# A change to a kernel

A Trainium2 kernel in raw Bass. Each change is traced through the code before it is run; then its result is given, and at the end why.

## The inputs

From the reference program:

~~~python
D_MODEL = 1024
BATCH = 1
SEQ = 1024
DEPTH = 2
DEC_BATCH = 8
DEC_SEQ = 4
PAST_LEN = 8192
PAGE_SIZE = 128
N_MIXERS = 2
BRANCH = D_MODEL
HEAD_DIM = 128
N_HEADS = BRANCH // HEAD_DIM
HEAD_DK = HEAD_DIM
HEAD_DV = HEAD_DIM
CONV_W = 3
HGRN_CHUNK = 64
N_CONV_LAYERS = (DEPTH + 1) // 2
N_HGRN_LAYERS = DEPTH // 2
RMS_EPS = 1e-6
LOG_F_FLOOR = -20.0
kernel_name = "hybrid_shortconv_hgrn2_decode_step"
_drawn_inputs = setup_inputs
def setup_inputs(seed: int = 0) -> dict:
    key = jax.random.key(seed)
    ks = jax.random.split(key, 11)
    E = BRANCH
    return {
        "x_prompt": jax.random.normal(ks[0], (BATCH, SEQ, D_MODEL), jnp.float32),
        "x_sample": jax.random.normal(ks[1], (DEC_BATCH, DEC_SEQ, D_MODEL), jnp.float32),
        "state_conv": jax.random.normal(ks[2], (N_CONV_LAYERS, DEC_BATCH, CONV_W - 1, E), jnp.float32),
        "state_hgrn": 0.5 * jax.random.normal(ks[3], (N_HGRN_LAYERS, DEC_BATCH, N_HEADS, HEAD_DK, HEAD_DV), jnp.float32),
        "norm_pre": 1.0 + 0.05 * jax.random.normal(ks[4], (DEPTH, D_MODEL), jnp.float32),
        "w_in": jax.random.normal(ks[5], (DEPTH, D_MODEL, 4 * E), jnp.float32) * D_MODEL ** -0.5,
        "conv_w": jax.random.normal(ks[6], (N_CONV_LAYERS, CONV_W, E), jnp.float32) * CONV_W ** -0.5,
        "hgrn_lb_logits": 0.5 * jax.random.normal(ks[7], (N_HGRN_LAYERS, E), jnp.float32),
        "hgrn_onorm": 1.0 + 0.05 * jax.random.normal(ks[8], (N_HGRN_LAYERS, HEAD_DV), jnp.float32),
        "w_out": jax.random.normal(ks[9], (DEPTH, E, D_MODEL), jnp.float32) * E ** -0.5,
        "norm_post": 1.0 + 0.05 * jax.random.normal(ks[10], (DEPTH, D_MODEL), jnp.float32),
    }
def setup_inputs(seed=0):
    import zlib
    import numpy as np
    out = dict(_drawn_inputs(seed))
    spreads = {}
    factors = {}
    for name, (base, spread) in spreads.items():
        noise = np.random.default_rng([zlib.crc32(name.encode()), seed]).standard_normal(out[name].shape)
        drawn = base * np.exp(spread * noise) if base else spread * noise
        out[name] = __import__('jax').numpy.asarray(drawn.astype(out[name].dtype))
    for name, factor in factors.items():
        out[name] = (out[name] * factor).astype(out[name].dtype)
    return out
~~~

## The kernel

This version passes the check below. Parts that the changes do not touch are left out, as marked.

~~~python
from contextlib import ExitStack
import concourse.bass as bass
from concourse import mybir
F32 = mybir.dt.float32
F32R = mybir.dt.float32r
U8 = mybir.dt.uint8
ALU = mybir.AluOpType
ACT = mybir.ActivationFunctionType
AX = mybir.AxisListType
P = 128
HP = P // 2
D = 1024
KT = D // P
NP = 1024
NB, NS = 8, 4
NSAMP = NB * NS
T = NP + NSAMP
CH = T // 3
NCH = 3
CK = NP // P
# ... lines 21 to 34 left out
class Events:
    def __init__(self, sem, names):
        self.sem, self.names = sem, list(names)
        self.index = {n: k for k, n in enumerate(self.names)}
        self.cursor = 0
    def now(self, name):
        assert self.names[self.cursor % len(self.names)] == name, (name, self.names[self.cursor % len(self.names)])
        self.cursor += 1
        return self.sem
    def many(self, *names):
        for n in names:
            self.now(n)
        return self.sem, len(names)
    def at(self, round_, name):
        return round_ * len(self.names) + self.index[name] + 1
def build(nc, x_prompt, x_sample, state_conv, state_hgrn, norm_pre, w_in, conv_w, lb_logits, onorm,
          w_out, norm_post, y_prompt, y_sample, conv_p, conv_s, hgrn_p, hgrn_s):
    ctx = ExitStack()
    with ctx:
        def sb(name, shape, dt=F32):
            return ctx.enter_context(nc.sbuf_tensor(name, shape, dt))
        def sem(name):
            return ctx.enter_context(nc.semaphore(name))
# ... lines 58 to 83 left out
        ident = sb("ident", [P, P])
# ... lines 85 to 138 left out
        r_kt = pl.take((CK + 1) * P)
        r_K = pl.take(T)
        r_Q, r_f, r_q, r_kr, r_vr, r_g = [pl.take(T) for _ in range(6)]
        r_vt = pl.take((CK + 1) * P)
# ... lines 143 to 146 left out
        r_tt = sb("r_tt", [P, T // 2])
        r_qb = sb("r_qb", [P, NB * (NSAMP + NS)])
        os_at = nc.sbuf_base
        r_os = sb("r_os", [P, P])
        STK = 3 * NSAMP
        k_stk = r_os
        v_stk = nc.alloc_sbuf_tensor_at("v_stacked", [P, P], F32R, offset=os_at)
        kv_stk = nc.alloc_sbuf_tensor_at("kv_stacked", [P, (CK + 1) * P], F32R, offset=arena_at + 4 * CK * P)
        r_as = sb("r_as", [NSAMP, NSAMP])
# ... lines 156 to 162 left out
        o_t = rows_at(5 * D + 224 + T)
        o_g = rows_at(8 * T + 64)
        o_tr = [rows_at(8 * T + 64 + (1 + i) * D) for i in range(2)]
        assert 8 * T + 64 + 3 * D <= ARENA
        y_smp = [rows_at(5 * D), o_tr[0]]
        STAGE_AT = (5 * D + 224 + T + D, 8 * T + 64 + 2 * D)
        stage = [nc.alloc_sbuf_tensor_at(f"sample_stage{i}", [P, 2 * KT * NSAMP], F32R, offset=arena_at + 4 * at)
                 for i, at in enumerate(STAGE_AT)]
        def o_part(i, half):
            rows = (wraw[:, 0].rearrange("p k c -> p (k c)"), wraw[:, 1].rearrange("p k c -> p (k c)"), r_q, r_vr)[i]
            return rows[:, half * HALF:(half + 1) * HALF]
        bank = [ctx.enter_context(nc.psum_tensor(f"bank{i}", [P, 512], F32)) for i in range(8)]
        x1_dram = nc.dram_tensor("x1_scratch", (T, D), F32, kind="Internal").ap()
# ... lines 176 to 181 left out
        pool_ev = Events(sem("pool_ev"), ["id0", "id"] + [f"m{m}{s}" for m in MASKED for s in "abc"]
                         + [f"b{g}{s}" for g in range(3) for s in "abc"]
                         + ["d0", "d1", "d2", "e0", "e1", "e2", "qb0", "as0"])
        S_AN = Events(sem("start_act_norm"), ["sq", "sd"])
        S_AT = Events(sem("start_act_split"), ["hi"])
        S_DN = Events(sem("start_dve_norm"), ["rs", "xn"])
        S_DT = Events(sem("start_dve_split"), ["ta", "tb"])
        S_LO = Events(sem("start_dve_lo"), ["lo"])
        T_DVE = Events(sem("sums_dve"), ["t1", "t3", "t2", "l7", "l6", "l5", "t4", "l4"])
        T_ACT = Events(sem("sums_act"), ["h5", "h7", "h6", "h4"])
        S_PE = Events(sem("start_pe"), ["ta", "tb"])
        eps_set = sem("eps_set")
        K_PE, K_DVE, K_ACT = sem("const_pe"), sem("const_dve"), sem("const_act")
        F_ACT = Events(sem("first_act"), [f"g{q}" for q in range(NQ)])
        F_DVE = Events(sem("first_dve"), ["st", "cw", "a0", "a1", "a2", "last", "o"])
        W_HI = Events(sem("block_hi"), PRODUCTS)
        W_LO = Events(sem("block_lo"), ["s3", "s1", "m1", "m2", "s2", "s4", "m6", "m7", "m5", "m4", "m3"])
        M_PE = Events(sem("block_product"), [f"{m}{q}" for m in PRODUCTS for q in range(2)])
        C_ACT = Events(sem("conv_act"), [f"{s}{side}{q}" for side in "ab" for s in ("m1", "u2", "m7") for q in range(2)]
                       + ["g1", "g0"])
        PAIR = [f"c{x}{{}}{q}" for x in ("11", "22", "21") for q in range(2)]
        C_DVE = Events(sem("conv_dve"), [n.format("a") for n in PAIR] + ["u0", "u10", "u11", "st", "cw", "a0", "a1", "a2", "last"]
                       + [n.format("b") for n in PAIR[0:2]] + ["acc0"] + [n.format("b") for n in PAIR[2:]])
        O_DVE = Events(sem("conv_out_dve"), ["acc10", "acc11", "oz", "o"])
# ... lines 206 to 208 left out
        A_PO = Events(sem("out_act"), ["s0", "s1", "sd1", "sq", "sd2"])
        V_PO = Events(sem("out_dve"), ["t0", "ms", "t1", "rs", "x1", "rs2", "xn"])
        P_TR = Events(sem("turn_pe"), ["ta", "tb"])
        V_TR = Events(sem("turn_dve"), ["ga", "gb", "lo"])
        A_TR = Events(sem("turn_act"), ["hi"])
        A_P2 = Events(sem("out2_act"), ["s0", "s1", "sd1"])
        V_P2 = Events(sem("out2_dve"), ["t0", "ms", "t1", "rs", "x"])
        first_half_x = sem("first_half_x")
        S_ACT = Events(sem("sample_low_act"), ["l0", "l1"])
        S_STG = Events(sem("sample_stage_act"), ["hi", "lo"])
        S_SUM = Events(sem("sample_sum_dve"), ["y0", "y1"])
        V_Y = Events(sem("out2_sum"), ["y0", "y1"])
        q_sig, z_sig = sem("q_sig"), sem("z_sig")
        PR = Events(sem("rec_pe"), ["vt", "dg", "kst", "L8", "L16", "os", "us", "L32", "L64",
                                    "kt", "u", "o0", "o1"])
        VR = Events(sem("rec_dve"), ["lb", "v3", "qc", "k", "fa", "f", "tt", "g4", "g3", "ri", "i3", "i2", "i1", "kq",
                                     "vl", "vs", "u2", "am", "as", "w4", "u4", "qb", "k3c", "kl", "w8", "c8", "u8", "w16", "c16", "u16", "w32", "c32", "u32", "ss",
                                     "sn0", "snew", "w64", "c64", "u64"]
                    + [f"s{c}" for c in range(CK)] + ["r0", "r1", "rs", "rss", "on0", "on1", "ons"])
        AR = Events(sem("rec_act"), ["gc", "vh", "vt", "kts", "os", "sqs", "kt", "sq0", "sq1", "sd", "sds"])
        pool_rec, pool_one, am_zero = sem("rec_pool"), sem("gate_ones"), sem("am_zero")
        E_ACT = Events(sem("last_head_act"), ["fa", "k", "qc"])
        ot_done, o_rdy, o_hi, o_lo = sem("ot_done"), sem("o_rdy"), sem("o_hi"), sem("o_lo")
        s0_in, s0_out, sp_out = sem("s0_in"), sem("s0_out"), sem("sp_out")
        g_in = sem("norm_post_in")
        xr_in = [sem(f"residual_in{i}") for i in range(3)]
        stored = [sem(f"rows_stored{i}") for i in range(3)]
        cout = sem("conv_out")
        NW1 = 4
        NW2, NW3 = NW1 + KT, NW1 + 5 * KT
        LOADED = 2 * (KT - 1)
# ... lines 240 to 253 left out
        def rows_of(i):
            return P if i < CK else NSAMP
# ... lines 256 to 366 left out
        def _(pool):
            pool.memset(ident[:, :], 0.0).then_inc(pool_ev.now("id0"), 1)
# ... lines 369 to 403 left out
            def spread_v(h):
# ... lines 405 to 409 left out
                pool.wait_ge(VR.sem, VR.at(h, "kq"))
                pool.memset(r_am, 0.0).then_inc(am_zero, 1)
                pool.wait_ge(VR.sem, VR.at(h, "vs"))
# ... lines 413 to 419 left out
        def _(pe):
            pe.wait_ge(pool_ev.sem, pool_ev.at(0, "id"))
            pe.wait_ge(vec_in, 5 * 16)
            nc.tensor.transpose(bank[7][:, 0:65], st_vec[0:65, :], ident[0:65, 0:65]).then_inc(K_PE, 1)
# ... lines 424 to 494 left out
            def pair_products(j, side, first=False):
# ... lines 496 to 529 left out
                block_product(p, "m5", X, False, lambda q: pe.wait_ge(C_ACT.sem, C_ACT.at(j - 1, f"u2{s}{q}")))
# ... lines 531 to 539 left out
            pe.wait_ge(C_DVE.sem, C_DVE.at(KT - 2, "last"))
# ... lines 541 to 566 left out
            def products(k, halves_, w, src, i, start, stop):
                r = rows_of(i)
                if i == TT - 1:
                    return sample_products(k, halves_, w, src, 0 if src is o0 else 1, start, stop)
# ... lines 571 to 577 left out
            def turn_rows(i):
# ... lines 579 to 582 left out
                for half, name in enumerate(("ta", "tb")):
                    for k in range(4):
                        kk = half * 4 + k
                        mm = nc.tensor.transpose(bank[6 + half][:, k * P:k * P + r],
                                                 o_n[i % 2][0:r, kk * P:(kk + 1) * P], ident[0:r, 0:r])
# ... lines 588 to 610 left out
            for i in range(3, TT):
                pe.wait_ge(V_PO.sem, V_PO.at(i - 3, "t1"))
                for k in range(KT):
# ... lines 614 to 617 left out
                    elif i == TT - 1 and k < 2:
# ... lines 619 to 622 left out
            def tokens(c, n=P):
                return slice(c * P, c * P + n)
            def level(h, m):
                b = bank[3 + LEVELS.index(m) % 2]
                if m >= 32:
                    for i in range(NP // (2 * m)):
                        at = 2 * i * m
                        mm = nc.tensor.matmul(b[0:m, i * m:(i + 1) * m], r_K[:, at:at + m], r_Q[:, at + m:at + 2 * m],
                                              start=True, stop=True)
                else:
                    for i in range(2 * CK):
                        at, rows = i * HP, slice(i % 2 * HP, (i % 2 + 1) * HP)
                        rhs = r_Q[:, at:at + HP].rearrange("p (b two r) -> p b two r", two=2, r=m)[:, :, 1, :]
                        mm = nc.tensor.matmul(b[rows, i * HP // 2:(i + 1) * HP // 2].rearrange("p (b r) -> p b r", r=m),
                                              r_K[:, at:at + HP], rhs, start=True, stop=True)
                mm.then_inc(PR.now(f"L{m}"), 1)
# ... lines 639 to 661 stand in the diff
                        nc.tensor.matmul(bank[3 + i // CK][rows, i % CK * HP:(i % CK + 1) * HP], r_K[:, at:at + HP],
                                         r_Q[:, at:at + HP], start=True, stop=True)
                    nc.tensor.matmul(bank[7][0:NSAMP, 0:NSAMP], r_K[:, NP:], r_Q[:, NP:], start=True,
                                     stop=True).then_inc(PR.now("dg"), 1)
                elif s == 5:
                    pe.wait_ge(VR.sem, VR.at(h, "k3c"))
                    nc.tensor.transpose(bank[7][0:STK, 0:P], k_stk[:, 0:STK], ident[:, :]).then_inc(PR.now("kst"), 1)
                    level(h, 8)
                elif s == 6:
                    pe.wait_ge(VR.sem, VR.at(h, "w8"))
                    level(h, 16)
                    pe.wait_ge(AR.sem, AR.at(h, "kts"))
                    pe.wait_ge(VR.sem, VR.at(h, "kl"))
                    pe.wait_ge(s0_in, h * 16 + 16)
                    for b in range(NB):
                        nc.tensor.matmul(bank[7][0:NSAMP, 0:P], r_qb[:, b * NSAMP:(b + 1) * NSAMP], r_s[:, tokens(b)],
                                         start=(b == 0), stop=False)
                    mm = nc.tensor.matmul(bank[7][0:NSAMP, 0:P], r_as[0:NSAMP, :], r_vt[0:NSAMP, CK * P:],
                                          start=False, stop=True)
                    mm.then_inc(PR.now("os"), 1)
                    pe.wait_ge(AR.sem, AR.at(h, "vt"))
                    for half in range(2):
                        mm = nc.tensor.matmul(bank[5 + half][:, :], kv_stk[0:STK, CK * P:],
                                              kv_stk[0:STK, half * 512:(half + 1) * 512], start=True, stop=True)
                    mm.then_inc(PR.now("us"), 1)
                elif s == MID:
                    pe.wait_ge(VR.sem, VR.at(h, "w16"))
                    level(h, 32)
                elif s == 7:
                    pe.wait_ge(VR.sem, VR.at(h, "w32"))
                    level(h, 64)
                elif s == 8:
                    pe.wait_ge(VR.sem, VR.at(h, "w64"))
                    for c in range(CK):
                        mm = nc.tensor.transpose(bank[5 + c // 4][:, tokens(c % 4)], r_K[:, tokens(c)], ident[:, :])
                    mm.then_inc(PR.now("kt"), 1)
                elif s == 9:
                    pe.wait_ge(AR.sem, AR.at(h, "kt"))
                    for c in range(CK):
                        mm = nc.tensor.matmul(bank[5 + c // 4][:, tokens(c % 4)], r_kt[:, tokens(c)], r_vt[:, tokens(c)],
                                              start=True, stop=True)
                    mm.then_inc(PR.now("u"), 1)
                elif s == 10:
                    pe.wait_ge(VR.sem, VR.at(h, f"s{CK - 1}"))
                    for c in range(CK):
                        dst = bank[3 + c // 4][:, tokens(c % 4)]
                        mm = nc.tensor.matmul(dst, r_am[:, tokens(c)], r_vt[:, tokens(c)], start=True, stop=(c == 0))
                        if c:
                            mm = nc.tensor.matmul(dst, r_Q[:, tokens(c)], r_s[:, tokens(c - 1)], start=False, stop=True)
                        if c % 4 == 3:
                            mm.then_inc(PR.now(f"o{c // 4}"), 1)
# ... lines 713 to 724 left out
            def iteration(j, last):
                base = NW2 - 1 + 4 * j
                for t in range(4):
                    runs = list(tile(base + t, (1 + t) % 2, bank_use(base + t)))
                    for c in range(NCH):
                        runs[c](mid=(lambda: rec(j - 1, MID, last)) if 3 * t + c == 7 else None)
                        rec(j - 1, 3 * t + c, last)
# ... lines 732 to 757 left out
            for s in range(12):
                if s < 2:
                    runs[s]()
                if s == 4:
                    pe.wait_ge(AR.sem, AR.at(KT - 1, "vt"))
                    keep_pace(5, 8)
                if s == 7:
                    rec(KT - 1, MID, KT - 2)
                    pe.wait_ge(VR.sem, VR.at(KT - 1, "c16"))
                    keep_pace(4, 8)
                if s == 8:
                    pe.wait_ge(VR.sem, VR.at(KT - 1, "c32"))
# ... lines 770 to 779 left out
            for n, i in enumerate(ORDER2):
# ... lines 781 to 784 left out
                elif n == 1:
                    pe.wait_ge(o_rdy, KT)
# ... lines 787 to 800 left out
        def _(act):
            A = nc.scalar.activation
            def split_hi(s, half, used, dst=None):
                act.wait_ge(w_in_s[s], (half + LOADED) * 16)
                act.wait_ge(proj_done, used)
                A(wsplit[:, s, 0] if dst is None else dst, wraw[:, s], ACT.Copy).then_inc(w_hi, 1)
            def normalise(i):
# ... lines 808 to 814 left out
                A(small[0:r, 16 + i:17 + i], small[0:r, i:i + 1], ACT.Sqrt, bias=eps[0:r, :],
                  scale=1.0 / D).then_inc(S_AN.now("sd"), 1)
            def first_hi(t):
# ... lines 818 to 820 left out
                A(wsplit[:, t % 2, 0], wraw[:, t % 2], ACT.Copy).then_inc(w_hi, 1)
# ... lines 822 to 857 left out
            def sums_hi(name, event, dst):
# ... lines 859 to 862 left out
                A(B_OP[dst][0], h_raw[:, kk * KH:(kk + 1) * KH, tt * HT:(tt + 1) * HT],
                  ACT.Copy).then_inc(T_ACT.now(name), 1)
            def block_hi(p, name, first=False):
# ... lines 866 to 877 left out
                A(w_block(name)[0], A_RAW[name], ACT.Copy).then_inc(W_HI.now(name), 1)
# ... lines 879 to 890 left out
            def move(j, what, s, banks, product, dst, guard):
                p = 2 * j - 2 + "ab".index(s)
                for q in range(2):
# ... lines 894 to 896 left out
                    A(dst[:, q * QT:(q + 1) * QT], bank[banks[q]][:, 0:QT], ACT.Copy).then_inc(C_ACT.now(f"{what}{s}{q}"), 1)
            def conv_pair(j, side, first=False, last=False):
# ... lines 899 to 942 left out
                if side:
                    act.wait_ge(C_DVE.sem, C_DVE.at(j - 1, "c22b1"))
                    A(o_raw[:, bass.ds(j * T + HT, HT)], c_gate[:, HT:], ACT.Sigmoid).then_inc(C_ACT.now("g1"), 1)
                if following:
                    block_hi(p + 1, "m4")
                if side:
                    act.wait_ge(C_DVE.sem, C_DVE.at(j - 1, "c21b1"))
                    A(o_raw[:, bass.ds(j * T, HT)], c_gate[:, 0:HT], ACT.Sigmoid).then_inc(C_ACT.now("g0"), 1)
            def conv_o_hi(k):
# ... lines 952 to 956 left out
                A(planes(reg_a)[0][:, k], o_raw[:, k * T:(k + 1) * T], ACT.Copy).then_inc(oc_hi, 1)
            def out_hi(k):
# ... lines 959 to 961 left out
                A(wout_tile(reg_b, k)[0].rearrange("p (k c) -> p k c", k=KT), wraw[:, n % 2], ACT.Copy).then_inc(w_hi, 1)
# ... lines 963 to 973 left out
            for half in range(2):
                act.wait_ge(tail_pe, 2)
                A(c_last18[0:18, half * 512:(half + 1) * 512], bank[6 + half][0:18, :], ACT.Copy).then_inc(tail_act, 1)
# ... lines 977 to 983 left out
            def stage_sample(layer):
                for i, src in enumerate(planes((reg_a, reg_b)[layer])):
                    A(stage[layer][:, :].rearrange("p (k s t) -> p k s t", k=KT, s=2)[:, :, i], src[:, :, NP:],
                      ACT.Copy).then_inc(S_STG.now(("hi", "lo")[i]), 1)
            def sample_low(layer, b):
                for half in range(2):
                    A(y_smp[layer][0:NSAMP, half * HALF:(half + 1) * HALF], bank[b + half][NSAMP:2 * NSAMP, :],
                      ACT.Copy).then_inc(S_ACT.now(f"l{half}"), 1)
# ... lines 992 to 1003 left out
            def turned_hi(i):
                r = rows_of(i)
                act.wait_ge(V_TR.sem, V_TR.at(i, "gb"))
                A(planes(reg_a)[0][:, :, i * P:i * P + r], o_tr[i % 2].rearrange("p (k t) -> p k t", k=KT)[:, :, 0:r],
                  ACT.Copy).then_inc(A_TR.now("hi"), 1)
            def evac(kind, c, done, h):
                act.wait_ge(proj_done, done)
                src = bank[c][:, 0:CH]
                cols = slice(c * CH, (c + 1) * CH)
                if kind == "q":
                    if h is not None and c == 0:
                        act.wait_ge(VR.sem, VR.at(h, "qc"))
                    A(r_q[:, cols], src, ACT.Sigmoid).then_inc(q_sig, 1)
                elif kind == "z":
                    A(r_g[:, cols], src, ACT.Sigmoid).then_inc(z_sig, 1)
                elif kind == "v":
                    A(r_vr[:, cols], src, ACT.Copy).then_inc(bank_free[c], 1)
# ... lines 1021 to 1027 left out
            for i in range(TT):
                r = rows_of(i)
                act.wait_ge(V_PO.sem, V_PO.at(i, "ms"))
                root(i, "ms", "sd", r).then_inc(A_PO.now("sd1"), 1)
# ... lines 1032 to 1049 left out
            def turn_hi(h):
                act.wait_ge(o_rdy, h + 1)
                A(reg_b[:, bass.ds(h * 2 * T, T)], r_o, ACT.Copy).then_inc(o_hi, 1)
            states = r_s.rearrange("p (b v) -> p b v", b=NB)
            def rec(h, s, last):
                if s == 0:
                    if last is not None:
                        act.wait_ge(ot_done, last + 1)
                    act.wait_ge(VR.sem, VR.at(h, "tt"))
                    gates = r_f.rearrange("p (b n) -> p b n", n=B8)
                    two = r_tt[:, :].rearrange("p (b n) -> p b n", n=B4)
                    for dst, n, src in ((r_gk, 2, gates[:, :, 3]), (r_gk, 1, two[:, :, 1]),
                                        (r_gq, 4, gates[:, :, 4]), (r_gq, 5, two[:, :, 2])):
                        ins = A(dst.rearrange("p (b n) -> p b n", n=B8)[:, :, n], src, ACT.Copy)
                    ins.then_inc(AR.now("gc"), 1)
                elif s == 1:
                    if last is None:
                        act.wait_ge(V_TR.sem, V_TR.at(TT - 1, "lo"))
                    else:
                        act.wait_ge(sp_out, h * 16)
                    act.dma_start(states, state_hgrn[0, :, bass.ds(h, 1)].rearrange("b h k v -> k (b h) v")).then_inc(s0_in, 16)
                    act.wait_ge(PR.sem, PR.at(h, "vt"))
                    A(v_stk[0:STK, :], bank[7][0:STK, P:2 * P], ACT.Copy).then_inc(AR.now("vh"), 1)
                    for half in range(2):
                        ins = A(r_vt[:, half * 512:(half + 1) * 512], bank[5 + half][:, :], ACT.Copy)
                    ins.then_inc(AR.now("vt"), 1)
                    if last is not None:
                        turn_hi(last)
                elif s == 5:
                    act.wait_ge(PR.sem, PR.at(h, "kst"))
                    act.wait_ge(pool_rec, h + 1)
                    A(kv_stk[0:STK, CK * P:], bank[7][0:STK, 0:P], ACT.Copy).then_inc(AR.now("kts"), 1)
                elif s == 6:
                    act.wait_ge(PR.sem, PR.at(h, "os"))
                    A(r_os[0:NSAMP, :], bank[7][0:NSAMP, 0:P], ACT.Copy).then_inc(AR.now("os"), 1)
                    act.wait_ge(AR.sem, AR.at(h, "os"))
                    A(bank[7][0:NSAMP, P:2 * P], r_os[0:NSAMP, :], ACT.Square,
                      accum_out=small[0:NSAMP, CK:CK + 1]).then_inc(AR.now("sqs"), 1)
                elif s == 7:
                    act.wait_ge(VR.sem, VR.at(h, "snew"))
                    act.dma_start(hgrn_s[0, :, bass.ds(h, 1)].rearrange("b h k v -> k (b h) v"), states).then_inc(s0_out, 16)
                elif s == 8:
                    act.wait_ge(PR.sem, PR.at(h, "kt"))
                    for half in range(2):
                        ins = A(r_kt[:, half * 512:(half + 1) * 512], bank[5 + half][:, :], ACT.Copy)
                    ins.then_inc(AR.now("kt"), 1)
                elif s == 10:
                    act.wait_ge(PR.sem, PR.at(h, "o1"))
                    for half in range(2):
                        A(r_sq[:, half * 512:(half + 1) * 512], bank[3 + half][:, :], ACT.Square).then_inc(AR.now(f"sq{half}"), 1)
                    act.wait_ge(VR.sem, VR.at(h, "r1"))
                    A(small[:, 16:16 + CK], small[:, 0:CK], ACT.Sqrt, bias=eps[:, :], scale=1.0 / P).then_inc(AR.now("sd"), 1)
                    A(small[0:NSAMP, 16 + CK:17 + CK], small[0:NSAMP, CK:CK + 1], ACT.Sqrt, bias=eps[0:NSAMP, :],
                      scale=1.0 / P).then_inc(AR.now("sds"), 1)
# ... lines 1104 to 1117 left out
            def iteration(j, last):
                for t, kind in enumerate("qzvf"):
                    for c in range(NCH):
# ... lines 1121 to 1123 left out
                        rec(j - 1, 3 * t + c, last)
# ... lines 1125 to 1127 left out
            def move_parts(first, last):
                for n in range(first, last):
                    act.wait_ge(part_done, n + 1)
                    A(o_part(n // 2, n % 2), bank[n % 3][:, :], ACT.Copy).then_inc(part_moved, 1)
# ... lines 1132 to 1138 left out
            A(r_Q, r_q, ACT.Copy).then_inc(E_ACT.now("qc"), 1)
# ... lines 1140 to 1176 left out
            for n in range(TT):
# ... lines 1178 to 1182 left out
                root(n, "ms", "sd", r).then_inc(A_P2.now("sd1"), 1)
        @block.vector
        def _(dve):
            V = nc.vector
            def split_lo(count, s, dst=None, hi=None):
                dve.wait_ge(w_hi, count)
                d, h = (wsplit[:, s, 1], wsplit[:, s, 0]) if dst is None else (dst, hi)
                V.tensor_tensor(d, wraw[:, s], h.bitcast(F32), ALU.subtract).then_inc(w_lo, 1)
# ... lines 1191 to 1196 left out
            V.tensor_tensor(st_lb[:, 0], cst[:, LBL:LBL + KT], cst[:, LBL:LBL + KT], ALU.subtract).then_inc(K_DVE, 1)
            def normalise(i):
                r = P if i < 8 else NSAMP
                dve.wait_ge(S_AN.sem, S_AN.at(i, "sd"))
# ... lines 1201 to 1226 left out
            def first_lo(t):
                dve.wait_ge(w_hi, t + 1)
                V.tensor_tensor(wsplit[:, t % 2, 1], wraw[:, t % 2], wsplit[:, t % 2, 0].bitcast(F32),
                                ALU.subtract).then_inc(w_lo, 1)
# ... lines 1231 to 1253 left out
            V.tensor_tensor(lb[:, 0], st_lb[:, 3], st_lb[:, 3], ALU.subtract).then_inc(K_DVE, 1)
# ... lines 1255 to 1262 left out
            def taps(j, ev, round_):
# ... lines 1264 to 1278 left out
                V.tensor_copy(c_last[:, bass.ds(j * 18 + 2, 16)].rearrange("p (b w) -> p b w", b=NB),
                              us[:, :, NS:]).then_inc(ev.now("last"), 1)
            B11, B12 = h_raw[:, 0:KH, 0:HT], h_raw[:, 0:KH, HT:]
            B21, B22 = h_raw[:, KH:, 0:HT], h_raw[:, KH:, HT:]
            def sums_lo(name, hi_name, src, dst):
                dve.wait_ge(T_ACT.sem, T_ACT.at(0, hi_name))
                V.tensor_tensor(B_OP[dst][1], src, B_OP[dst][0].bitcast(F32), ALU.subtract).then_inc(T_DVE.now(name), 1)
# ... lines 1286 to 1301 left out
            def block_lo(p, *names):
                for name in names:
                    dve.wait_ge(W_HI.sem, W_HI.at(p, name))
                    hi, lo = w_block(name)
                    V.tensor_tensor(lo, A_RAW[name], hi.bitcast(F32), ALU.subtract).then_inc(W_LO.now(name), 1)
# ... lines 1307 to 1309 left out
            V.tensor_tensor(B11, B12, B11, ALU.subtract).then_inc(T_DVE.now("t1"), 1)
            dve.wait_ge(T_DVE.sem, T_DVE.at(0, "t1"))
            V.tensor_tensor(B12, B22, B12, ALU.subtract).then_inc(T_DVE.now("t3"), 1)
# ... lines 1313 to 1322 left out
            V.tensor_tensor(B22, B22, B11, ALU.subtract).then_inc(T_DVE.now("t2"), 1)
# ... lines 1324 to 1341 left out
            V.tensor_tensor(o_raw[:, 0:T], c_gate, c_acc, ALU.mult).then_inc(F_DVE.now("o"), 1)
            V.tensor_tensor(B21, B21, B22, ALU.subtract).then_inc(T_DVE.now("t4"), 1)
# ... lines 1344 to 1353 left out
            def conv_o_lo(k):
                dve.wait_ge(oc_hi, k + 1)
                hi, lo = planes(reg_a)
                V.tensor_tensor(lo[:, k], o_raw[:, k * T:(k + 1) * T], hi[:, k].bitcast(F32), ALU.subtract).then_inc(oc_lo, 1)
# ... lines 1358 to 1440 left out
            def sample_sum(layer, b):
                for half in range(2):
                    own = y_smp[layer][0:NSAMP, half * HALF:(half + 1) * HALF]
                    dve.wait_ge(S_ACT.sem, S_ACT.at(layer, f"l{half}"))
                    V.tensor_tensor(own, own, bank[b + half][0:NSAMP, :], ALU.add).then_inc(S_SUM.now(f"y{half}"), 1)
                return [y_smp[layer][:, half * HALF:(half + 1) * HALF] for half in range(2)]
            def scaled_y(n, r, V_ev, A_ev, sources, x_ready, split=False):
# ... lines 1448 to 1455 left out
                V.reciprocal(col(n, "rs", r), col(n, "sd", r)).then_inc(V_ev.now("rs"), 1)
# ... lines 1457 to 1476 left out
            def turned_lo(i):
# ... lines 1478 to 1480 left out
                V.tensor_tensor(hl[:, :, i * P:i * P + r], o_tr[i % 2].rearrange("p (k t) -> p k t", k=KT)[:, :, 0:r],
                                hh[:, :, i * P:i * P + r].bitcast(F32), ALU.subtract).then_inc(V_TR.now("lo"), 1)
# ... lines 1483 to 1512 left out
            def level(h, m):
                dve.wait_ge(VR.sem, VR.at(h, f"u{m // 2}"))
                dve.wait_ge(PR.sem, PR.at(h, f"L{m}"))
                nb = NP // (2 * m)
                kl, _ = pairs(r_K[:, 0:NP], m)
                _, qr = pairs(r_Q[:, 0:NP], m)
                tt = r_tt[:, 0:NP // 2].rearrange("p (b two r) -> p b two r", two=2, r=m // 2)[:, :, :, 0]
                tl, tr = tt[:, :, 0], tt[:, :, 1]
                V.tensor_tensor(qr, qr, tl.unsqueeze(2).broadcast_to([P, nb, m]), ALU.mult)
                V.tensor_tensor(kl, kl, tr.unsqueeze(2).broadcast_to([P, nb, m]), ALU.mult).then_inc(VR.now(f"w{m}"), 1)
                b = bank[3 + LEVELS.index(m) % 2]
                if m >= 32:
                    for i in range(64 // m):
                        rows, cols = slice(2 * i * m, (2 * i + 1) * m), slice((2 * i + 1) * m, (2 * i + 2) * m)
# ... lines 1527 to 1539 left out
            def prepare(h, final=False):
# ... lines 1541 to 1543 left out
                V.tensor_copy(r_vt[:, CK * P:CK * P + STK].rearrange("p (g t) -> p g t", g=3),
                              r_vr[:, NP:].unsqueeze(1).broadcast_to([P, 3, NSAMP])).then_inc(VR.now("v3"), 1)
                if final:
                    dve.wait_ge(E_ACT.sem, E_ACT.at(0, "fa"))
                else:
                    V.tensor_copy(r_Q, r_q).then_inc(VR.now("qc"), 1)
                    dve.wait_ge(VR.sem, VR.at(h, "lb"))
                    V.tensor_scalar(r_K, r_kr, lbh[:, 1:2], None, ALU.mult).then_inc(VR.now("k"), 1)
                    V.tensor_scalar(r_f, r_f, lbh[:, 1:2], lbh[:, 0:1], ALU.mult, ALU.add).then_inc(VR.now("fa"), 1)
                    dve.wait_ge(VR.sem, VR.at(h, "fa"))
                V.tensor_scalar(r_f, r_f, F_FLOOR, None, ALU.max).then_inc(*VR.many(*(("qc", "k", "fa", "f") if final else ("f",))))
                dve.wait_ge(VR.sem, VR.at(h, "f"))
# ... lines 1556 to 1562 stand in the diff
                dve.wait_ge(o_hi, h + 1)
                V.tensor_tensor(reg_b[:, bass.ds(h * 2 * T + T, T)], r_o, reg_b[:, bass.ds(h * 2 * T, T)].bitcast(F32),
                                ALU.subtract).then_inc(o_lo, 1)
            def rec(h, s, last, final=False):
                f1, f2, f5, f6, f7 = [every(r_f, B8, i) for i in (1, 2, 5, 6, 7)]
                t1, t2, t3 = [every(r_tt[:, :], B4, i) for i in (1, 2, 3)]
                gk, gq = [[every(g, B8, i) for i in range(B8)] for g in (r_gk, r_gq)]
                if s == 0:
                    if final:
                        dve.wait_ge(E_ACT.sem, E_ACT.at(0, "qc"))
                    if last is not None:
                        gate(last)
# ... lines 1575 to 1583 left out
                    V.tensor_tensor(gq[1], gq[0], f1, ALU.mult).then_inc(VR.now("i3"), 1)
                    dve.wait_ge(VR.sem, VR.at(h, "i3"))
                    V.tensor_tensor(gk[5], gk[6], f6, ALU.mult)
                    V.tensor_tensor(gq[2], gq[1], f2, ALU.mult).then_inc(VR.now("i2"), 1)
                    dve.wait_ge(VR.sem, VR.at(h, "i2"))
                    V.tensor_tensor(gk[4], gk[5], f5, ALU.mult).then_inc(VR.now("i1"), 1)
                elif s == 1:
                    dve.wait_ge(VR.sem, VR.at(h, "i1"))
                    dve.wait_ge(AR.sem, AR.at(h, "gc"))
                    dve.wait_ge(pool_one, h + 1)
                    V.tensor_tensor(r_kq, r_kq, arena[:, 0:2 * T], ALU.mult).then_inc(VR.now("kq"), 1)
                    dve.wait_ge(PR.sem, PR.at(h, "vt"))
                    dve.wait_ge(AR.sem, AR.at(h, "vh"))
                    third = slice(2 * NSAMP, 3 * NSAMP)
                    V.tensor_tensor(v_stk[third, :], bank[7][third, P:2 * P], v_stk[third, :].bitcast(F32),
                                    ALU.subtract).then_inc(VR.now("vl"), 1)
                    V.tensor_copy(r_vt[0:NSAMP, CK * P:], bank[7][0:NSAMP, P:2 * P]).then_inc(VR.now("vs"), 1)
                    if last is not None and not final:
                        turn_lo(last)
                elif s == 3:
                    dve.wait_ge(PR.sem, PR.at(h, "dg"))
                    dve.wait_ge(am_zero, h + 1)
                    V.tensor_tensor(every(r_tt[:, :], 2, 0), every(r_tt[:, :], 2, 0), every(r_tt[:, :], 2, 1),
                                    ALU.mult).then_inc(VR.now("u2"), 1)
                    for half in range(2):
                        ins = V.copy_predicated(r_am[:, half * 512:(half + 1) * 512].rearrange("p (c t) -> p c t", c=4),
                                                mask8[:, :].unsqueeze(1).broadcast_to([P, 4, P]),
                                                bank[3 + half][:, :].rearrange("p (c t) -> p c t", c=4))
                    ins.then_inc(VR.now("am"), 1)
                    V.copy_predicated(r_as[:, :], mask4[:, :], bank[7][0:NSAMP, 0:NSAMP]).then_inc(VR.now("as"), 1)
                    dve.wait_ge(VR.sem, VR.at(h, "u2"))
                    quads = every(r_tt[:, :], 2, 0)
                    for i, ap in enumerate((r_Q, r_K)):
                        whole = ap[:, 0:NP].rearrange("p (b n) -> p b n", n=B8)
                        V.tensor_tensor(whole, whole, every(quads[:, 0:NP // B4], 2, i).unsqueeze(2)
                                        .broadcast_to([P, NP // B8, B8]), ALU.mult)
                        own = ap[:, NP:].rearrange("p (b two n) -> p b two n", two=2, n=B4)[:, :, i]
                        ins = V.tensor_tensor(own, own, every(quads[:, NP // B4:], 2, i).unsqueeze(2)
                                              .broadcast_to([P, NB // 2, B4]), ALU.mult)
                    ins.then_inc(VR.now("w4"), 1)
                    dve.wait_ge(VR.sem, VR.at(h, "w4"))
                    tl, tr = [every(r_tt[:, 0:NP // 2], B4, 2 * i) for i in range(2)]
                    V.tensor_tensor(tl, tl, tr, ALU.mult).then_inc(VR.now("u4"), 1)
                    V.tensor_copy(r_qb[:, :].rearrange("p (b s) -> p b s", b=NB)[:, :, 0:NS],
                                  r_Q[:, NP:].rearrange("p (b s) -> p b s", b=NB)).then_inc(VR.now("qb"), 1)
                    dve.wait_ge(pool_rec, h + 1)
                    V.tensor_copy(k_stk[:, 0:STK].rearrange("p (g t) -> p g t", g=3),
                                  r_K[:, NP:].unsqueeze(1).broadcast_to([P, 3, NSAMP])).then_inc(VR.now("k3c"), 1)
                elif 5 <= s <= 6:
                    if s == 5:
                        dve.wait_ge(AR.sem, AR.at(h, "kts"))
                        second = slice(NSAMP, 2 * NSAMP)
                        V.tensor_tensor(kv_stk[second, CK * P:], bank[7][second, 0:P],
                                        kv_stk[second, CK * P:].bitcast(F32), ALU.subtract).then_inc(VR.now("kl"), 1)
                    level(h, 1 << (s - 2))
                elif s == 7:
                    level(h, 32)
                    dve.wait_ge(PR.sem, PR.at(h, "us"))
                    dve.wait_ge(VR.sem, VR.at(h, "u2"))
                    st = r_s.rearrange("p (b v) -> p b v", b=NB)
                    tot = r_tt[:, NP // 2:].rearrange("p (b two) -> p b two", two=2)[:, :, 0]
                    V.tensor_tensor(st, st, tot.unsqueeze(2).broadcast_to([P, NB, P]), ALU.mult).then_inc(VR.now("ss"), 1)
                    dve.wait_ge(VR.sem, VR.at(h, "ss"))
# ... lines 1647 to 1650 left out
                elif s == 9:
                    dve.wait_ge(PR.sem, PR.at(h, "u"))
                    dve.wait_ge(s0_out, h * 16 + 16)
                    for c in range(CK):
                        cols = slice(c * P, (c + 1) * P)
# ... lines 1656 to 1663 left out
                elif s == 10:
                    for half in range(2):
                        dve.wait_ge(AR.sem, AR.at(h, f"sq{half}"))
                        V.tensor_reduce(small[:, 4 * half:4 * half + 4], r_sq[:, half * 512:(half + 1) * 512]
                                        .rearrange("p (c v) -> p c v", c=4), AX.X, ALU.add).then_inc(VR.now(f"r{half}"), 1)
                    dve.wait_ge(AR.sem, AR.at(h, "sd"))
                    V.reciprocal(small[:, 32:32 + CK], small[:, 16:16 + CK]).then_inc(VR.now("rs"), 1)
                    dve.wait_ge(AR.sem, AR.at(h, "sds"))
                    V.reciprocal(small[0:NSAMP, 32 + CK:33 + CK], small[0:NSAMP, 16 + CK:17 + CK]).then_inc(VR.now("rss"), 1)
                    dve.wait_ge(VR.sem, VR.at(h, "rss"))
                    for half in range(2):
                        V.tensor_tensor(r_kt[:, half * 512:(half + 1) * 512].rearrange("p (c v) -> p c v", c=4),
# ... lines 1676 to 1678 left out
                    V.tensor_scalar(r_kt[0:NSAMP, CK * P:], r_os[0:NSAMP, :], small[0:NSAMP, 32 + CK:33 + CK], None,
                                    ALU.mult).then_inc(VR.now("ons"), 1)
            def evac(kind, c, j):
                sig, buf = (q_sig, r_q) if kind == "q" else (z_sig, r_g)
                cols = slice(c * CH, (c + 1) * CH)
# ... lines 1684 to 1753 left out
~~~

## The check

Each version is built for the chip and then run in the instruction-level simulator with its race detector on. The run must end, and the outputs must be finite and agree with the reference within bounds. A version can fail by a data race, a semaphore race, a deadlock, NaN or inf, wrong values, a read of memory that it has not written, or a refusal by the build. The simulator fills memory that was never written with NaN and refuses most reads of bytes that still belong to an earlier tile.

## Change 1, to the kernel above

~~~diff
--- before.py
+++ after.py
@@ -639,23 +639,22 @@
             def turn_output(h):
                 pe.wait_ge(VR.sem, VR.at(h, "ons"))
                 for c in range(CK):
-                    nc.tensor.transpose(bank[5 + c // 4][:, tokens(c % 4)], r_kt[:, tokens(c)], ident[:, :])
+                    nc.tensor.transpose(bank[3 + c // 4][:, tokens(c % 4)], r_kt[:, tokens(c)], ident[:, :])
                 nc.tensor.transpose(bank[7][:, 256:256 + NSAMP], r_kt[0:NSAMP, CK * P:],
                                     ident[0:NSAMP, 0:NSAMP]).then_inc(ot_done, 1)
             def rec(h, s, last):
                 if s == 0:
                     if last is not None:
                         turn_output(last)
-                elif s == 1:
                     for c in range(NCH):
                         pe.wait_ge(bank_free[c], emptied(bank_use(NW2) + 2 + 4 * h))
-                    if last is not None:
-                        pe.wait_ge(o_rdy, last + 1)
                     pe.wait_ge(VR.sem, VR.at(h, "v3"))
                     for c in range(CK):
                         nc.tensor.transpose(bank[5 + c // 4][:, tokens(c % 4)], r_vr[:, tokens(c)], ident[:, :])
                     nc.tensor.transpose(bank[7][0:STK, 128:256], r_vt[:, CK * P:CK * P + STK], ident[:, :]).then_inc(PR.now("vt"), 1)
                 elif s == 3:
+                    if last is not None:
+                        pe.wait_ge(o_rdy, last + 1)
                     pe.wait_ge(VR.sem, VR.at(h, "vs"))
                     for i in range(2 * CK):
                         at, rows = i * HP, slice(i % 2 * HP, (i % 2 + 1) * HP)
@@ -1556,7 +1555,7 @@
                 V.tensor_tensor(r_tt[:, :], every(r_f, 2, 0), every(r_f, 2, 1), ALU.mult).then_inc(VR.now("tt"), 1)
             def gate(h):
                 dve.wait_ge(ot_done, h + 1)
-                for a, b, src in ((0, 512, bank[5][:, :]), (512, NP, bank[6][:, :]), (NP, T, bank[7][:, 256:256 + NSAMP])):
+                for a, b, src in ((0, 512, bank[3][:, :]), (512, NP, bank[4][:, :]), (NP, T, bank[7][:, 256:256 + NSAMP])):
                     ins = V.scalar_tensor_tensor(r_o[:, a:b], src, cst[:, ONRM:ONRM + 1], r_g[:, a:b], ALU.mult, ALU.mult)
                 ins.then_inc(o_rdy, 1)
             def turn_lo(h):
~~~

### Trace

1. The diff, hunk by hunk.
- Hunk 1a: the eight transposes of `turn_output` write bank[3], bank[4] instead of bank[5], bank[6]; the bank[7][:, 256:288] transpose is unchanged.
- Hunk 1b: `elif s == 1:` is removed, so the `bank_free` waits, the "v3" wait and the "vt" transposes (bank[5], bank[6], bank[7][0:96, 128:256]) run at s == 0, straight after `turn_output(last)`.
- Hunk 1c: `pe.wait_ge(o_rdy, last + 1)` moves from before the "vt" transposes to s == 3, before the "dg" matmuls into bank[3], bank[4], bank[7].
- Hunk 2: `gate` on DVE reads bank[3], bank[4] instead of bank[5], bank[6]; its third read stays `bank[7][:, 256:256 + NSAMP]`.

2. Are banks 3 and 4 free when `turn_output(last)` writes them? Their last writer is s == 10 of head `last` ("o0", "o1"). ACT reads them for "sq0", "sq1"; DVE waits on both before "r0", "r1", and "ons" comes later on DVE. `turn_output` begins with `pe.wait_ge(VR.sem, VR.at(h, "ons"))`. VR is a counter, so that value also includes "on0" and "on1", whose input operands stand in lines left out. Every printed reader is closed by this wait.

3. Shapes. c = 0..3 fills bank[3] columns 0..511, c = 4..7 fills bank[4]. `gate` reads (0, 512) from bank[3] and (512, 1024) from bank[4] after `dve.wait_ge(ot_done, h + 1)`. Layout matches, fp32 throughout, one PSUM input per instruction.

4. Do the "dg" matmuls overwrite banks 3, 4 before `gate` has read them? i = 0..15 writes `bank[3 + i // CK]`, so bank 3 for i < 8 and bank 4 after. The moved `pe.wait_ge(o_rdy, last + 1)` stands in front: h = 1 needs 1, h = 7 needs 7, each the count after `gate(last)`. With last = None no gate exists. Closed.

5. Banks 5 and 6 for the "vt" transposes. Earlier readers: ACT's "kt" copy of head `last` and DVE's s == 9 work after "u". PE waited on AR "kt" at s == 9 and on VR "s7" at s == 10, and "ons" again at s == 0. `gate` no longer touches these banks, so they need no `o_rdy` wait.

6. Deadlock from moving the waits one step earlier? "v3" is incremented in `prepare(h)`; its call site and guards (lines 1541 to 1543, 1684 onward) are left out, as are `emptied` and `bank_use`. PE's rec(h, 0) follows `runs[0]` of the tile for t = 0 rather than `runs[1]`. In the VR order "v3" precedes "tt", and ACT's s == 0 already waits on "tt", so `prepare` lies at or before DVE's s == 0. The v evacuation for head h belongs to an earlier iteration (kind order "qzvf", rec(j - 1)). No cycle shows in printed lines.

7. Which wait went with the removed position? `o_rdy >= last + 1` guarded all nine "vt" transposes, including `nc.tensor.transpose(bank[7][0:STK, 128:256], ...)`. `gate(last)` still reads `bank[7][:, 256:256 + NSAMP]`, partitions 0..127, as its third instruction. The PE write covers partitions 0..95 (STK = 96), quadrants 0, 1, 2 of bank 7. Columns 128..255 and 256..287 are disjoint, but bank and quadrants are shared.

8. Does anything still order that write against that read? Take h = 1, last = 0. PE: wait "ons"(0), nine transposes, `ot_done` becomes 1, `bank_free` waits, wait VR.at(1, "v3"), eight transposes, bank[7] transpose. DVE: `gate(0)` starts at `ot_done >= 1`, reads bank 3, bank 4, bank 7. DVE does not wait on PR "vt" until s == 1, after `gate`. In the other direction, only "v3" could carry order. Inside DVE's s == 0, `gate(last)` comes first; lines 1575 to 1583 follow and are left out. If `prepare(h)` were called there, "v3"(h) would follow `gate`. For the final head the printed `if final: dve.wait_ge(E_ACT.sem, E_ACT.at(0, "qc"))` precedes `gate`, and "qc" there is ACT's work tied to `prepare(final=True)`, whose E_ACT "fa" wait comes after "v3"; this points to `prepare` being called before `rec(h, 0)`, but the call is not printed. No printed line places "v3" after `gate`. The `bank_free` increments printed come from ACT's v evacuation and do not involve `gate`.

9. Consequence. The Trainium skill, page "PSUM — Partial Sum Buffer", states that a TensorE write and a VectorE read on one bank and quadrant collide even at disjoint columns, and that PSUM must be guarded by bank and quadrant. Both streams are released by the same `ot_done` increment, so the accesses are unordered for h = 1..7.

10. Remaining bank 7 traffic. ACT's "sqs" write at [0:32, 128:256] of head `last` is behind AR "sds", which DVE waits on before "ons": ordered. The "dg" write to bank[7][0:32, 0:32] is behind the moved `o_rdy` wait and "vs".

11. Weighing. Banks 3 to 6 are closed, values and shapes match, no deadlock shows. The open item is the "vt" write to bank 7 against `gate`'s read of bank 7, which lost its only printed ordering. The forecast is a PSUM bank conflict, first at h = 1; a pass would need the unprinted `prepare` call to follow `gate`.

Verdict before the run: it fails with a data race (chance of passing: 36 in 100).

### Result

The version failed with a data race.

~~~text
PsumBankConflict: PSUM bank conflict (core 0): DVE READ(bank7) and the earlier PE WRITE(bank7) both use PSUM bank 7, partitions 0-31, and nothing orders them: the earlier instruction is PE instruction #4012 and engine DVE is only synchronized with PE instructions through #4003.
Prior Instruction I-3160 :  PE Matmult out=[dt.float32@bank7_set+128:[[512, 96], [1, 128]]] in=[dt.float32@ident_set:[[128, 128], [1, 128]], dt.float32@arena_set+10592:[[11800, 128], [1, 96]]] start_tensor_calc=True stop_tensor_calc=True is_transpose=True tile_size=(128, 128) tile_position=(0, 0)  update:S[rec_pe]++1
Current Instruction I-6568 : DVE TensorScalarPtr out=[dt.float32@arena_set+7424:[[11800, 128], [1, 32]]] in=[dt.float32@bank7_set+256:[[512, 128], [1, 32]], dt.float32@cst_set+64:[[65, 128], [1, 1]], dt.float32@arena_set+9536:[[11800, 128], [1, 32]]] op0=AluOpType.mult reverse0=False op1=AluOpType.mult reverse1=False apply_transpose=False is_tensor_scalar_addr=False is_scalar_tensor_tensor=True is_tensor_tensor_scan=False negate_second_output=False  update:S[o_rdy]++1
~~~

## Trying a fix

Steps 7 to 9 found this fault: PE I-3160 is the 96-partition "vt" transpose at bank7+128, DVE I-6568 the third read of `gate` at bank7+256. DVE knows PE only through #4003, not #4012. That bank 7 write alone must wait for `o_rdy`, at s == 1.

~~~diff
--- before.py
+++ after.py
@@ -652,8 +652,9 @@
                     for c in range(CK):
                         nc.tensor.transpose(bank[5 + c // 4][:, tokens(c % 4)], r_vr[:, tokens(c)], ident[:, :])
+                elif s == 1:
+                    if last is not None:
+                        pe.wait_ge(o_rdy, last + 1)
                     nc.tensor.transpose(bank[7][0:STK, 128:256], r_vt[:, CK * P:CK * P + STK], ident[:, :]).then_inc(PR.now("vt"), 1)
                 elif s == 3:
-                    if last is not None:
-                        pe.wait_ge(o_rdy, last + 1)
                     pe.wait_ge(VR.sem, VR.at(h, "vs"))
                     for i in range(2 * CK):
~~~

The bank 7 write now follows `gate(last)`, and "vt" is signalled at s == 1 as before the change, so the event order and the wait's place are old ones. The eight early transposes stay at s == 0. The same wait still precedes the "dg" writes to banks 3 and 4. The risk left is the tail after the last head, whose left-out lines may use bank 3 or 4 while `gate` reads them; a pass is more likely. Chance of passing: 73 in 100.

The patched version passed the check.

The run confirms that the fault is cured in the simulator, with banks 3 and 4 and the eight early transposes kept; the patched version was not run on a chip. Given up: the wait's move to `s == 3`, and an early "vt", so ACT's copies from banks 5 and 6 again follow `gate`. The forecast's worry about the tail rested on left-out lines.

## Why change 1 failed

The rule comes from the Trainium skill, "PSUM — Partial Sum Buffer": two engines that access one bank and quadrant at the same time collide even at disjoint columns. Before the change, `pe.wait_ge(o_rdy, last + 1)` stood in front of all nine transposes and so protected the "vt" write to bank 7 too. By that page, if the two overlap on a chip, the run ends with `PSUM_COLLISION`, status 1004, and mostly wrong data for the reader (not run).

The trace in hindsight. Step 7 decided it, and steps 8 and 9 followed it to the pair that the message names.

One phrase of step 9 does not match the code: `ot_done` does not release both streams. Of the two, only DVE waits on it; PE carries the increment itself and runs on through the `bank_free` and "v3" waits. The conclusion that the accesses are unordered still holds.

Step 8 rested on the unprinted call of `prepare`; the failing run settles that "v3" does not order the write after `gate` for the head that raced. Step 10 leaves out ACT's "vh" copy out of bank 7: with "vt" early, no printed line orders it against the read in `gate` either, and the patch's wait in front of "vt" orders both. Steps 2, 5 and 6 also rested on left-out lines. The patched version keeps the move to banks 3 and 4 and the `bank_free` and "v3" waits at `s == 0`, which supports those steps in the simulator only. The message gives no head, so "first at h = 1" stays likely.

To carry over. When a semaphore wait that guards PSUM is moved later, list every bank that the instructions it used to precede read or write, and every bank that the instructions it waits for read or write; two engines on a shared bank and quadrant need an order, from this wait or another, even at disjoint columns.
